# A change to a kernel

A Trainium2 kernel in raw Bass. Each change is traced through the code before it is run; then its result is given, and at the end why.

## The inputs

From the reference program:

~~~python
D_MODEL = 1024
BATCH = 1
SEQ = 256
DEPTH = 2
GRID_W = 64
CTX_LEN = 256
N_MIXERS = 2
N_HEADS = 16
N_KV_HEADS = 4
HEAD_DIM = D_MODEL // N_HEADS
GROUP = N_HEADS // N_KV_HEADS
Q_DIM = N_HEADS * HEAD_DIM
KV_DIM = N_KV_HEADS * HEAD_DIM
WINDOW = 128
BLOCK = 128
ROPE_THETA = 10000.0
ROPE_QUARTER = HEAD_DIM // 4
CONV_WIDTH = 3
D_FF = 2816
N_MOD = 9
RMS_EPS = 1e-6
NEG_INF = -1e30
HALF_STEP = 0.5
GROUP_WIDTH = 256
MIX_WIDTH = 4 * GROUP_WIDTH
Q_BLOCK = 128
EPS = 1e-6
A_HEADS = 4
A_HEAD_DIM = 64
IDX_HEADS = 8
IDX_DIM = 32
TOPK_MAX = 256
REL_BUCKETS = 32
REL_MAX_DIST = 128
B_HEADS = 4
B_KEY_DIM = 32
B_VAL_DIM = 64
B_GATE_RANK = 16
B_GATE_TAU = 16.0
B_CHUNK = 64
C_CHANNELS = 256
C_KERNEL = 31
D_HEADS = 4
D_Q_RANK = 256
D_KV_RANK = 128
D_NOPE = 64
D_ROPE = 32
D_V = 64
D_QK = D_NOPE + D_ROPE
IN_WIDTH = sum(IN_WIDTHS)
_drawn_inputs = setup_inputs
def setup_inputs(seed=0):
    out = dict(first_inputs(seed))
    for name, value in second_inputs(seed + 1).items():
        if name != "x":
            out[name + "_2"] = value
    return out
def setup_inputs(seed=0):
    import zlib
    import numpy as np
    out = dict(_drawn_inputs(seed))
    spreads = {}
    factors = {'attn_sink': 8.0,
     'a_q_norm_2': 8.0,
     'a_k_norm_2': 8.0,
     'b_gate_bias_2': 3.088,
     'b_out_norm_2': 3.081,
     'd_qa_norm_2': 8.0,
     'd_kva_norm_2': 4.753,
     'd_q_norm_2': 8.0,
     'd_k_norm_2': 8.0,
     'rel_bias_2': 2.851}
    for name, (base, spread) in spreads.items():
        noise = np.random.default_rng([zlib.crc32(name.encode()), seed]).standard_normal(out[name].shape)
        drawn = base * np.exp(spread * noise) if base else spread * noise
        out[name] = __import__('jax').numpy.asarray(drawn.astype(out[name].dtype))
    for name, factor in factors.items():
        out[name] = (out[name] * factor).astype(out[name].dtype)
    return out
~~~

## The kernel

This version passes the check below. Parts that the changes do not touch are left out, as marked.

~~~python
from contextlib import ExitStack
import numpy as np
import concourse.bass as bass
from concourse import mybir
F32 = mybir.dt.float32
F32R = mybir.dt.float32r
U32 = mybir.dt.uint32
ACT = mybir.ActivationFunctionType
ALU = mybir.AluOpType
AXX = mybir.AxisListType.X
P = 128
D = 1024
DC = D // P
T = 256
TT = T // P
DFF = 2816
FC = DFF // P
RING = 4
# ... lines 19 to 23 left out
C_A, C_G = 0, 2
B_Q, B_K, B_V, B_G, B_R = 4, 5, 6, 8, 9
D_Q, D_KV, D_PE = 11, 13, 14
A_Q, A_K, A_V, I_Q, I_K, I_W = 15, 17, 19, 21, 23, 24
N_IN = 25
# ... lines 29 to 31 left out
LEVELS = 6
# ... lines 33 to 113 left out
VEC = {}
# ... lines 115 to 124 left out
def build(nc, xin, wst, cvec, vecs, ctabs, attabs, mixtabs, bup, relb, onehot, out):
    es = ExitStack()
    with es:
        def sb(name, shape, dt=F32, ctx=es):
            return ctx.enter_context(nc.sbuf_tensor(name, shape, dt))
        sems = {}
        def S(name):
            if name not in sems:
# ... lines 133 to 138 stand in the diff
        gt = sb("gt", [P, 2, 2 * T])
        ut = sb("ut", [P, 2, 2 * T])
        sq = sb("sq", [P, 2, 2 * T])
        modb = sb("modb", [4, 512])
        rt = sb("rt", [P, 2 * T])
        rstd = sb("rstd", [P, 2 * T])
# ... lines 145 to 148 left out
        MOD = sb("MOD", [P, 2, NMOD * DC, 2])
        CA = sb("CA", [P, 2, 3, DC, 2])
        CG = sb("CG", [P, 2, 3, DC, 2])
        epsc = sb("epsc", [P, 1])
        zc = sb("zc", [P, 1])
        stepper = sb("stepper", [P, 4])
        ones, ident, bones64, ones96, permW, permD = (tabs[:, P * i:P * (i + 1)] for i in range(6))
# ... lines 156 to 159 left out
        esel = tabs[:, 6 * P + 3 * T:]
# ... lines 161 to 190 left out
        with ExitStack() as c1:
            AK = sb("AK", [P, 2, 2 * T], F32, c1)
            AV = sb("AV", [P, 2, 2 * T], F32, c1)
            AQ = sb("AQ", [P, DC, T], F32, c1)
# ... lines 195 to 203 left out
        with ExitStack() as c1:
            Z = sb("Z", [P, N_IN, T], F32, c1)
            mtab = sb("mtab", [P, mixtabs.shape[1]], F32, c1)
            sqm = sb("sqm", [P, 8, T], F32, c1)
            rm = sb("rm", [P, 8 * T], F32, c1)
            cnf = sb("cnf", [P, 3, T], F32, c1)
            cn_hi = sb("cn_hi", [P, 3, T], F32R, c1)
            cn_lo = sb("cn_lo", [P, 3, T], F32R, c1)
            with ExitStack() as c2:
                OB = sb("OB", [P, 2, T], F32, c2)
                G1, G2 = OB[:, 0, :], OB[:, 1, :]
                EB = sb("EB", [P, LEVELS + 2, T], F32, c2)
                QP = sb("QP", [P, LEVELS + 1, T], F32, c2)
                KP = sb("KP", [P, LEVELS + 1, T], F32, c2)
# ... lines 218 to 229 stand in the diff
                PR = lambda k: sqm[:, 4:8, :] if k % 2 else DV
                PTm = sb("PTm", [P, TT, 4, T], F32, c2)
                am = sb("am", [P, 2, 16], F32, c2)
        CD, SD, scanm = (mtab[:, T * i:T * (i + 1)] for i in range(3))
        levm = mtab[:, 3 * T:(3 + LEVELS + 1) * T].rearrange("p (l k) -> p l k", l=LEVELS + 1)
        bandW = atab[:, 0:4 * T].rearrange("p (b k) -> p b k", b=2)
# ... lines 236 to 239 left out
        ps = es.enter_context(nc.psum_tensor("ps", [P, 8, 512], F32))
        def unit(b, i, step=4):
            return b + step * i, b % 4, 16 * (b // 4 + 1) + 4 * step * i
        def split_hi(act, b, i=0, step=4):
            if isinstance(i, int) and b + step * i >= UNITS:
                return
            u, s, landed = unit(b, i, step)
            act.wait_ge(S(f"raw_landed{s}"), landed)
            act.activation(w_hi[:, s, :], raw[:, s, :], ACT.Copy).then_inc(S("hi_ready"), 1)
        def split_lo(dve, b, i=0, step=4):
# ... lines 250 to 253 left out
            dve.tensor_tensor(w_lo[:, s, :], raw[:, s, :], w_hi[:, s, :],
                              ALU.subtract).then_inc(S("lo_ready"), 1)
        def tile(pe, s, k, psum, hi, lo, start, stop):
            wh, wl = w_hi[:, s, P * k:P * (k + 1)], w_lo[:, s, P * k:P * (k + 1)]
            pe.matmul(psum, wh, hi, start=start, stop=False)
            pe.matmul(psum, wh, lo, start=False, stop=False)
            return pe.matmul(psum, wl, hi, start=False, stop=stop)
        def mod_unit(pe, b, i, step, q, m):
# ... lines 262 to 264 left out
            pe.wait_ge(S("lo_ready"), u + 1)
# ... lines 266 to 269 left out
            mm.then_inc(S("unit_done"), 1)
        def mod_evacuate(act, done, l, m, col):
            act.wait_ge(S("unit_done"), done)
            act.wait_ge(S("mod_stored"), 16 * m + 1)
            act.activation(modb[:, :], ps[0:4, 6, :], ACT.Copy).then_inc(S("mod_evac"), 1)
# ... lines 275 to 286 left out
        def mod_finish(dve, l):
# ... lines 288 to 295 left out
            for part in range(3):
                for v in range(2):
# ... lines 298 to 301 left out
                    ins = dve.scalar_tensor_tensor(CG[:, l, part, :, v], MOD[:, l, m + 2 * DC:m + 3 * DC, v],
                                                   1.0 if part == 1 else 0.5, vec[:, g + DC:g + 2 * DC],
                                                   ALU.mult, ALU.mult)
            ins.then_inc(S("coef_ready"), 1)
            dve.wait_ge(S("coef_ready"), l + 1)
        def in_unit(pe, b, i, bank, N, step=4, h=None, hi=h_hi, lo=h_lo):
            u, s, _ = unit(b, i, step)
            pe.wait_ge(S("lo_ready"), u + 1)
# ... lines 310 to 313 left out
            mm.then_inc(S("unit_done"), 1)
        def wait_y(eng, c, t):
            if t < DC - 1:
                eng.wait_ge(S("y_done"), (DC - 1) * (c["out"] - 1) + t + 1)
            else:
                eng.wait_ge(S("unit_done"), c["unit"])
# ... lines 320 to 344 left out
        def _(pe):
# ... lines 346 to 368 left out
            def out_pe(c, kind, follower):
# ... lines 370 to 394 left out
                if kind not in ("gu", "gu_mod"):
                    pe.wait_ge(S("gated"), c["hid"])
# ... lines 397 to 407 left out
            def conv_pe(c):
                N, b = c["N"], c["unit"]
                for n in range(DC):
                    if n >= 2:
                        pe.wait_ge(S("gated"), c["hid"] + n - 1)
# ... lines 413 to 420 left out
            def attn_pe(c):
# ... lines 422 to 427 left out
                for n in range(10):
                    src = AK[:, n, 0:T] if n < 2 else AQ[:, n - 2, :]
# ... lines 430 to 451 left out
                def values(n):
                    cc, hf = n // 4, n // 2 % 2
                    pe.wait_ge(S("w_pt"), n + 1)
                    if hf == 0 and cc >= 2:
                        pe.wait_ge(S("gated"), c["hid"] + cc - 1)
# ... lines 457 to 473 left out
            def mix_pe(c):
                b, l = c["unit"], c["l"]
                def need(name, per, k):
                    pe.wait_ge(S(name), per * l + k)
                for n in range(N_IN):
# ... lines 479 to 481 left out
                    if n == B_G + 2:
                        need("m_evac", N_IN, B_G + 1)
                        pe.matmul(ps[:, 4, 0:T], bupt[:, l, :], Z[0:16, B_G, :], start=True, stop=True).then_inc(S("b_gate"), 1)
# ... lines 485 to 489 left out
                    elif n == D_KV + 3:
# ... lines 491 to 493 left out
                        pe.matmul(ps[:, 6, T:2 * T], ones, sqm[:, 2, :], start=True, stop=True).then_inc(S("m_ss1"), 1)
                    elif n == A_K + 4:
                        need("m_sqa", 1, 1)
                        need("b_g", 1, 1)
                        need("b_vb", 2, 1)
                        for m in range(2):
                            mm = pe.matmul(ps[:, 4 + m, :], bones64,
# ... lines 501 to 515 stand in the diff
                    if n == 0:
                        need("b_vb", 2, 2)
                        need("i_w", 1, 1)
                    if n >= 2:
                        need("i_r", 16, n - 1)
                    pe.matmul(ps[:, 6 + n % 2, 0:P * (qb + 1)], Z[r, I_Q + h // 4, P * qb:P * (qb + 1)],
                              Z[r, I_K, 0:P * (qb + 1)], start=True, stop=True).then_inc(S("i_s"), 1)
                for v in range(LEVELS + 1):
                    if v >= 1:
                        need("b_at", LEVELS + 1, v)
                    for h in range(4):
                        r = slice(32 * h, 32 * h + 32)
                        for t in range(TT):
                            kk = KP[r, v, P * t:P * (t + 1)] if v < LEVELS else Z[r, B_K, P * t:P * (t + 1)]
                            qq = QP[r, v, P * t:P * (t + 1)] if v < LEVELS else Z[r, B_Q, P * t:P * (t + 1)]
# ... lines 531 to 539 stand in the diff
                            mm = pe.matmul(ps[:, 6, 0:T], ones, sqm[:, n, :], start=(n == 0), stop=(n == 1))
                        mm.then_inc(S("m_ssc"), 1)
                        need("m_rta", 1, 1)
                        for k in range(3):
                            r = slice(64 * (k % 2), 64 * (k % 2) + 64)
                            mm = pe.matmul(ps[:, (7, 4, 5)[k], 0:2 * P], kdT[r, k // 2, :], VB[r, k // 2, :],
# ... lines 546 to 549 left out
                for h in range(4):
                    for t in range(TT):
                        r = slice(64 * (h % 2), 64 * (h % 2) + 64)
                        pe.matmul(ps[r, 4, T * (h // 2) + P * t:T * (h // 2) + P * (t + 1)],
                                  VB[:, t, 64 * h:64 * h + 64], AT[:, h, P * t:P * (t + 1)], start=True, stop=True)
                for m in range(2):
                    for k in range(1, 4):
# ... lines 557 to 592 stand in the diff
                    for h in range(4):
                        mm = pe.transpose(ps[:, 4 + t, P * h:P * (h + 1)], DV[:, h, P * t:P * (t + 1)], ident)
                mm.then_inc(S("d_vt"), 1)
                for m in range(2):
                    for t in range(TT):
                        mm = pe.transpose(ps[:, 7, P * (2 * t + m):P * (2 * t + m + 1)], Z[:, A_V + m, P * t:P * (t + 1)],
                                          ident)
                mm.then_inc(S("a_vt"), 1)
                def scores(k):
                    qb = k % TT
# ... lines 603 to 609 stand in the diff
                        else:
                            r = slice(64 * (h % 2), 64 * (h % 2) + 64)
                            g, qq, kk = pair_slot(h), Z[r, A_Q + h // 2, :], Z[r, A_K + h // 2, :]
                        mm = pe.matmul(ps[:, 4 * (k % 2) + g // 2, T * (g % 2):T * (g % 2) + kc],
                                       qq[:, P * qb:P * (qb + 1)], kk[:, 0:kc], start=True, stop=True)
                    mm.then_inc(S("s_s"), 1)
# ... lines 616 to 623 left out
                def values(k):
                    qb = k % TT
                    need("s_pt", 4, k + 1)
                    for h in range(4):
                        r = slice(64 * (h % 2), 64 * (h % 2) + 64)
                        for t in range(qb + 1):
                            vv, g = (VT[:, t, h, 64:128], h) if k < TT else (VA[:, t, h // 2, r], pair_slot(h))
                            mm = pe.matmul(ps[r, 6 + k // TT, T * (h // 2) + P * qb:T * (h // 2) + P * (qb + 1)], vv,
# ... lines 632 to 637 stand in the diff
                turn(0)
                scores(2)
                turn(1)
                values(0)
                scores(3)
                turn(2)
# ... lines 644 to 675 left out
        def _(act):
            def root(c, N, scale):
                act.wait_ge(S("ss_done"), DC * (c["norm"] + 1))
                act.activation(rt[:, 0:N], ps[:, 4, 0:N], ACT.Sqrt, bias=epsc[:, 0:1],
                               scale=scale).then_inc(S("rt_ready"), 1)
            def square(c, N, n, src):
                if DC * c["norm"] + n - 1 > 0:
                    act.wait_ge(S("ss_done"), DC * c["norm"] + n - 1)
                act.activation(sq[:, n % 2, 0:N], src, ACT.Square).then_inc(S("sq_ready"), 1)
# ... lines 685 to 691 left out
            def pre_act(c):
# ... lines 693 to 697 left out
                for t in range(DC):
                    act.wait_ge(S("tn_ready"), c["h"] + t + 1)
                    for v, r in halves(N):
                        a, s = coef(c["coef"], t, v)
                        ins = act.activation(hf[:, t, r], tn[:, t, r], ACT.Identity, bias=s, scale=a)
                    ins.then_inc(S("hf_ready"), 1)
            def pre2_act(c):
                for t in range(DC):
# ... lines 706 to 711 left out
                    act.activation(h_hi[:, t, 0:T], xT[:, t, 0:T], ACT.Identity, scale=a).then_inc(S("h_hi_ready"), 1)
                root(c, T, 1.0 / D)
            def gu_act(c):
                N, b = c["N"], c["unit"]
                with act.Fori(0, FC // 2) as i:
                    for j in range(2):
# ... lines 718 to 720 left out
                        else:
                            act.wait_ge(S("unit_done"), b + 2 * j + 1 + 4 * i)
# ... lines 723 to 725 left out
            def gu_mod_act(c):
                N, b = c["N"], c["unit"]
                with act.Fori(0, FC // 2) as i:
                    for j in range(2):
                        split_hi(act, b + 4 * j + 2, i, 8)
                        act.wait_ge(S("unit_done"), b + 4 * j + 1 + 8 * i)
# ... lines 732 to 759 left out
            def conv_act(c):
                b = c["unit"]
                for n in range(DC):
# ... lines 763 to 765 left out
                    act.wait_ge(S("unit_done"), first + (3 if n < MOD_CONV else 2))
                    if n >= 2:
                        act.wait_ge(S("cu_ready"), n - 1)
                    act.activation(gt[:, n % 2, :], ps[:, 3 * (n % 2) + 1, :], ACT.Copy).then_inc(S("cg_ready"), 1)
# ... lines 770 to 772 left out
                    if n >= 2:
                        act.wait_ge(S("gated"), c["hid"] + n - 1)
                    w = VEC["convw"] + DC + n
                    act.activation(cy[:, n % 2, :, :], cu[:, n % 2, :, 1:T + 1], ACT.Copy,
                                   scale=vec[:, w:w + 1]).then_inc(S("cy_ready"), 1)
# ... lines 778 to 783 left out
            def attn_act(c):
                b = c["unit"]
                act.wait_ge(S("unit_done"), b)
                act.dma_start(atab[:, :], attabs).then_inc(S("atab_loaded"), 16)
                for n in range(12):
                    split_hi(act, b + n + 2)
                    act.wait_ge(S("unit_done"), b + n + 1)
                    dst = AK[:, n, :] if n < 2 else AV[:, n - 2, :] if n < 4 else AQ[:, n - 4, :]
                    act.activation(dst, ps[:, n % 4, 0:2 * T if n < 4 else T], ACT.Copy).then_inc(S("w_evac"), 1)
                act.wait_ge(S("w_vt"), 1)
                for n in range(2):
                    act.activation(VV[:, :, P * n:P * (n + 1)],
                                   ps[:, 5 + n, :].rearrange("p (t v) -> p t v", t=4), ACT.Copy).then_inc(S("w_vv"), 1)
                def pt(n):
# ... lines 798 to 801 left out
                    act.activation(PTw[:, hf, :, P * qb:P * (qb + 1)],
                                   ps[:, 2 + n % 2, :].rearrange("p (t q) -> p t q", t=4), ACT.Copy).then_inc(S("w_pt"), 1)
                for n in range(32):
# ... lines 805 to 811 left out
                    act.activation(aw[:, n % 2, 3:4], vec[:, sk:sk + 1], ACT.Exp,
                                   bias=aw[:, n % 2, 1:2]).then_inc(S("w_e"), 1)
# ... lines 814 to 816 left out
            def mix_act(c):
                b, l = c["unit"], c["l"]
                def need(name, per, k):
                    act.wait_ge(S(name), per * l + k)
                act.wait_ge(S("unit_done"), b)
                act.dma_start(mtab[:, :], mixtabs).then_inc(S("mtab_loaded"), 16)
                for n in range(N_IN):
                    split_hi(act, b + n + 2)
                    if n >= 6:
# ... lines 826 to 828 left out
                        for q in range(first, first + PER_CHUNK if n < N_IN - 1 else 2 * KTAPS):
                            need("c_tap", 2 * KTAPS, max(q - 3, 2))
                            act.activation(tap(q), hp[:, q % 2, q // 2:q // 2 + T], ACT.Copy,
                                           scale=vec[:, VEC[f"cw{l}"] + q:VEC[f"cw{l}"] + q + 1]).then_inc(S("c_prod"), 1)
                    if n == C_G + 2:
                        need("m_evac", N_IN, C_G + 2)
                        act.activation(Z[:, C_G:C_G + 2, :], Z[:, C_G:C_G + 2, :], ACT.Sigmoid).then_inc(S("c_sig"), 1)
                    elif n == 11:
                        need("b_vt", 1, 1)
                        act.activation(VB[:, :, :].rearrange("p a t -> p (a t)"), ps[:, 5, :], ACT.Copy).then_inc(S("b_vb"), 1)
                    elif n == 12:
# ... lines 840 to 842 left out
                        act.activation(G2, G2, ACT.Exp, scale=-1.0).then_inc(S("b_a"), 1)
                    elif n == 13:
                        need("b_a", 3, 2)
                        act.activation(G2, G2, ACT.Ln, bias=1.0).then_inc(S("b_a"), 1)
                    elif n == 15:
                        need("m_evac", N_IN, D_KV + 1)
                        act.activation(sqm[:, 0:3, :], Z[:, D_Q:D_Q + 3, :], ACT.Square).then_inc(S("m_sq1"), 1)
                    elif n == 16:
                        need("b_e", 1, 1)
                        act.activation(EB[:, :, :], EB[:, :, :], ACT.Exp, scale=1 / 16).then_inc(S("b_p"), 1)
                    elif n == 18:
                        need("m_ss1", 1, 1)
                        act.activation(rm[:, 0:T], ps[:, 6, 0:T], ACT.Sqrt, bias=epsc[:, 0:1], scale=1 / 256)
                        act.activation(rm[:, T:2 * T], ps[:, 6, T:2 * T], ACT.Sqrt, bias=epsc[:, 0:1],
                                       scale=1 / 128).then_inc(S("m_rt"), 1)
                    elif n == 20:
                        need("m_evac", N_IN, A_K + 2)
                        act.activation(sqm[:, 4:8, :], Z[:, A_Q:A_Q + 4, :], ACT.Square).then_inc(S("m_sqa"), 1)
                    elif n == 23:
# ... lines 862 to 867 stand in the diff
                need("b_kt", 1, 1)
                act.activation(kdT[:, :, :].rearrange("p a t -> p (a t)"), ps[:, 6, 0:2 * P], ACT.Copy).then_inc(S("b_vb"), 1)
                for n in range(16):
                    kc = P * (n // 8 + 1)
                    need("i_s", 16, n + 1)
                    if n >= 2:
                        need("i_a", 16, n - 1)
                    act.activation(RI(n)[:, 0:kc], ps[:, 6 + n % 2, 0:kc], ACT.Relu, scale=32 ** -0.5).then_inc(S("i_r"), 1)
                need("c_tap", 2 * KTAPS, 2 * KTAPS)
                act.activation(sqm[:, 0:2, :], hc[:, :, :], ACT.Square).then_inc(S("m_sqc"), 1)
                need("m_ssc", 1, 1)
                act.activation(rm[:, 6 * T:7 * T], ps[:, 6, 0:T], ACT.Sqrt, bias=epsc[:, 0:1],
# ... lines 880 to 907 stand in the diff
                                   ACT.Copy).then_inc(S("d_vt2"), 1)
                need("a_vt", 1, 1)
                act.activation(VA[:, :, :, :].rearrange("p t a v -> p (t a v)"), ps[:, 7, :], ACT.Copy).then_inc(S("a_vt2"), 1)
                def exponentials(k):
                    kc = P * (k % TT + 1)
                    m = am[:, k % 2, :]
                    need("s_nm", 4, k + 1)
                    for h in range(4):
                        ins = act.activation(PR(k)[:, h, 0:kc], LG(k)[:, h, 0:kc], ACT.Exp, bias=m[:, 4 + h:5 + h],
                                             accum_out=m[:, 8 + h:9 + h])
                    ins.then_inc(S("s_e"), 1)
                def turned(k):
# ... lines 920 to 923 left out
                    for t in range(qb + 1):
                        ins = act.activation(PTm[:, t, :, P * qb:P * (qb + 1)],
                                             ps[:, 2 + t, :].rearrange("p (h q) -> p h q", h=4), ACT.Copy)
                    ins.then_inc(S("s_pt"), 1)
# ... lines 928 to 943 left out
            act.activation(cs[:, :, 0:2], cv[:, :, :], ACT.Copy).then_inc(S("cs_ready"), 1)
            act.wait_ge(S("bias_rows"), 1)
            act.activation(sqb[:, :, :], ps[:, 1:5, 0:384], ACT.Copy).then_inc(S("bias_copied"), 1)
# ... lines 947 to 974 left out
        def _(dve):
            def recip(c, N):
                dve.wait_ge(S("rt_ready"), c["norm"] + 1)
                dve.reciprocal(rstd[:, 0:N], rt[:, 0:N]).then_inc(S("rstd_ready"), 1)
# ... lines 979 to 994 left out
                        dve.scalar_tensor_tensor(xT[:, t, 0:T], ps[:, out_bank(t), 0:T], c["update"], xT[:, t, 0:T],
                                                 ALU.mult, ALU.add).then_inc(S("x_ready"), 1)
# ... lines 997 to 1004 left out
            def gu_late_dve(c):
                b, hid = c["unit"], c["hid"]
                with dve.Fori(0, FC // 2) as i:
                    for j in range(2):
                        split_lo(dve, b + 2 * j + 2, i)
                        dve.wait_ge(S("unit_done"), b + 2 * j + 1 + 4 * i)
                        dve.tensor_tensor(gt[:, j, 0:T], ps[:, j, 0:T], rstd[:, 0:T], ALU.mult).then_inc(S("gate_scaled"), 1)
                        split_lo(dve, b + 2 * j + 3, i)
                        dve.wait_ge(S("unit_done"), b + 2 * j + 2 + 4 * i)
# ... lines 1014 to 1017 left out
                        dve.tensor_tensor(ut[:, j, 0:T], gt[:, j, 0:T], sq[:, j, 0:T], ALU.mult).then_inc(S("gated"), 1)
            def gu_dve(c):
                N, b, hid = c["N"], c["unit"], c["hid"]
# ... lines 1021 to 1029 left out
            def gu_mod_dve(c):
                N, b, hid = c["N"], c["unit"], c["hid"]
# ... lines 1032 to 1050 left out
            def post_dve(c):
                N = c["N"]
                l, part = c["coef"]
                for t in range(DC):
                    dve.wait_ge(S("sq_ready"), DC * c["norm"] + t + 1)
                    for v, r in halves(N):
                        ins = dve.tensor_scalar(gy[:, t, r], ps[:, out_bank(t), r], CG[:, l, part, t, v:v + 1], None, ALU.mult)
# ... lines 1058 to 1073 left out
            def conv_dve(c):
                b, hid = c["unit"], c["hid"]
# ... lines 1076 to 1101 left out
            def attn_dve(c):
                b, hid = c["unit"], c["hid"]
# ... lines 1104 to 1116 left out
                def top(n):
                    qb = n % 2
                    sk = VEC["sink"] + 2 * (n // 4) + n // 2 % 2
                    dve.wait_ge(S("w_s"), n + 1)
                    if n >= 2:
                        dve.wait_ge(S("w_e"), 2 * (n - 1))
                    dve.tensor_tensor(sw[:, n % 2, :], ps[:, SCORE_BANK[n % 4], :], bandW[:, qb, :], ALU.add).then_inc(S("w_sb"), 1)
                    dve.wait_ge(S("w_sb"), n + 1)
                    dve.tensor_reduce(aw[:, n % 2, 0:1], sw[:, n % 2, :], AXX, ALU.max).then_inc(S("w_mx"), 1)
                    dve.wait_ge(S("w_mx"), n + 1)
                    dve.tensor_scalar(aw[:, n % 2, 1:2], aw[:, n % 2, 0:1], vec[:, sk:sk + 1], -1.0, ALU.max,
                                      ALU.mult).then_inc(S("w_nm"), 1)
                def norm(n):
# ... lines 1130 to 1133 left out
                    dve.reciprocal(aw[:, n % 2, 5:6], aw[:, n % 2, 4:5]).then_inc(S("w_rec"), 1)
# ... lines 1135 to 1139 left out
                def head_out(cc):
                    dve.wait_ge(S("w_pv"), 2 * cc + 2)
                    dve.wait_ge(S("ulo_ready"), hid + cc + 1)
                    dve.tensor_copy(ut[:, cc % 2, 0:T], ps[:, 4 + cc % 2, 0:T]).then_inc(S("gated"), 1)
# ... lines 1144 to 1151 left out
            def mix_dve(c):
                b, l, hid = c["unit"], c["l"], c["hid"]
                V = lambda name, i=0: vec[:, VEC[f"{name}{l}"] + i:VEC[f"{name}{l}"] + i + 1]
                def need(name, per, k):
                    dve.wait_ge(S(name), per * l + k)
                step = [S_STEP[0]]
                def then(ins):
                    ins.then_inc(S("dve_step"), 1)
                    step[0] += 1
                    dve.wait_ge(S("dve_step"), step[0])
                bb = EB[:, LEVELS, :]
                for n in range(N_IN):
                    split_lo(dve, b + n + 2)
                    dve.wait_ge(S("unit_done"), b + n + 1)
                    if n == B_Q:
                        dve.scalar_tensor_tensor(Z[:, n, :], ps[:, n % 4, 0:T], 32 ** -0.5, rstd[:, 0:T], ALU.mult,
                                                 ALU.mult).then_inc(S("m_evac"), 1)
                    else:
                        dve.tensor_tensor(Z[:, n, :], ps[:, n % 4, 0:T], rstd[:, 0:T], ALU.mult).then_inc(S("m_evac"), 1)
# ... lines 1171 to 1175 left out
                    elif n == 11:
                        need("b_gate", 1, 1)
                        dve.tensor_scalar(G1, ps[:, 4, 0:T], V("bg"), None, ALU.add).then_inc(S("b_g"), 1)
# ... lines 1179 to 1186 left out
                    elif n == 15:
# ... lines 1188 to 1195 left out
                        dve.tensor_tensor(EB[:, LEVELS + 1, :].rearrange("p (n s) -> p n s", s=64),
                                          w[:, :, 63:64].broadcast_to([P, 4, 64]), w, ALU.subtract).then_inc(S("b_e"), 1)
# ... lines 1198 to 1201 left out
                    elif n == 18:
                        dve.tensor_tensor(KP[:, 0:LEVELS, :], Z[:, B_K:B_K + 1, :].broadcast_to([P, LEVELS, T]),
                                          EB[:, 0:LEVELS, :], ALU.mult)
                        dve.tensor_tensor(KP[:, LEVELS, :], Z[:, B_K, :], EB[:, LEVELS + 1, :], ALU.mult).then_inc(S("b_qk"), 1)
# ... lines 1206 to 1208 left out
                    elif n == 21:
                        for m in range(3):
                            r = rm[:, T:2 * T] if m == 2 else rm[:, 0:T]
                            g = V("dkva") if m == 2 else V("dqa", m)
                            ins = dve.scalar_tensor_tensor(cnf[:, m, :], Z[:, D_Q + m, :], g, r, ALU.mult, ALU.mult)
                        then(ins)
                    elif n == 22:
                        then(dve.tensor_copy(cn_hi[:, :, :], cnf[:, :, :]))
                        dve.tensor_tensor(cn_lo[:, :, :], cnf[:, :, :], cn_hi[:, :, :], ALU.subtract).then_inc(S("d_cn"), 1)
# ... lines 1218 to 1227 left out
                def topk_rounds(qb, rounds):
                    kc = P * (qb + 1)
                    k0 = P if qb == 0 else 0
                    if rounds[0] == 0:
                        then(dve.tensor_tensor(SCI(qb)[:, 0:kc], SCI(qb)[:, 0:kc], caus1[:, k0:k0 + kc], ALU.mult))
                        then(dve.tensor_tensor(WK(0)[:, 0:kc], SCI(qb)[:, 0:kc], caus0[:, k0:k0 + kc], ALU.add))
                    for it in rounds:
                        then(dve.max(m8[:, it % 2, :], WK(it % 2)[:, 0:kc]))
                        then(dve.match_replace(WK(1 - it % 2)[:, 0:kc], m8[:, it % 2, :], WK(it % 2)[:, 0:kc], -3.3e38))
                def topk_bias(qb):
                    kc = P * (qb + 1)
                    k0 = P if qb == 0 else 0
# ... lines 1240 to 1254 stand in the diff
                        then(ins)
                        for k in (1, 2):
                            e = EB[:, LEVELS, 64 * k + 63:64 * k + 64]
                            dve.scalar_tensor_tensor(ST[:, k, :], ST[:, k - 1, :], e, ST[:, k, :], ALU.mult,
                                                     ALU.add).then_inc(S("b_s"), 1)
                            need("b_s", 2, k)
                        need("c_rt", 1, 1)
                        then(dve.reciprocal(rm[:, 6 * T:7 * T], rm[:, 6 * T:7 * T]))
                        for ch in range(2):
# ... lines 1264 to 1281 stand in the diff
                    dve.tensor_copy(ut[:, ch, 0:T], hc[:, ch, :]).then_inc(S("gated"), 1)
# ... lines 1283 to 1314 stand in the diff
                    then(dve.tensor_tensor(dt1[0:96, :, :], ps[0:96, 2 * n:2 * n + 2, :].rearrange("p a (b t) -> p (a b) t", b=2),
                                           SD[0:96, :].unsqueeze(1).broadcast_to([96, 4, T]), ALU.mult))
                    then(dve.tensor_tensor(x[0:96, :, :], x[0:96, :, :], CD[0:96, :].unsqueeze(1).broadcast_to([96, 4, T]),
                                           ALU.mult))
                    dve.tensor_tensor(x[0:96, :, :], x[0:96, :, :], dt1[0:96, :, :], ALU.add).then_inc(S("d_r"), 1)
                    need("d_r", 2, n + 1)
                def top(k):
                    qb = k % TT
                    kc, k0 = P * (qb + 1), P * (1 - qb)
                    lg, m = LG(k)[:, :, 0:kc], am[:, k % 2, :]
                    need("s_s", 4, k + 1)
                    b0 = 4 * (k % 2)
                    src = ps[:, b0:b0 + 2, :].rearrange("p a (b t) -> p (a b) t", b=2)[:, :, 0:kc]
                    if k < TT:
                        then(dve.scalar_tensor_tensor(lg, src, 96 ** -0.5, caus0[:, k0:k0 + kc].unsqueeze(1).broadcast_to([P, 4, kc]),
                                                      ALU.mult, ALU.add))
                    else:
                        then(dve.scalar_tensor_tensor(lg, src, 0.125, biasA[:, :, k0:k0 + kc], ALU.mult, ALU.add))
                        then(dve.tensor_tensor(lg, lg, BI(qb)[:, 0:kc].unsqueeze(1).broadcast_to([P, 4, kc]), ALU.add))
                    then(dve.tensor_reduce(m[:, 0:4], lg, AXX, ALU.max))
                    dve.tensor_scalar(m[:, 4:8], m[:, 0:4], -1.0, None, ALU.mult).then_inc(S("s_nm"), 1)
                def normalise(k):
                    kc, m = P * (k % TT + 1), am[:, k % 2, :]
                    need("s_e", 4, k + 1)
                    then(dve.reciprocal(m[:, 12:16], m[:, 8:12]))
                    for h in range(4):
                        ins = dve.tensor_scalar(PR(k)[:, h, 0:kc], PR(k)[:, h, 0:kc], m[:, 12 + h:13 + h], None, ALU.mult)
                    ins.then_inc(S("s_p"), 1)
                def values_out(a):
                    need("s_pv", 4, 2 * a + 2)
                    for ch in range(2):
                        dve.wait_ge(S("ulo_ready"), hid + 4 + 2 * a + ch + 1)
# ... lines 1347 to 1355 stand in the diff
                S_STEP[0] = step[0]
            dve.memset(epsc[:, :], EPS)
            dve.memset(zc[:, :], 0.0).then_inc(S("init"), 1)
            dve.wait_ge(S("small_loaded"), 96)
            dve.tensor_copy(rbb[:, :, :], rl[:, :].unsqueeze(2).broadcast_to([32, 4, P])).then_inc(S("rbb_ready"), 1)
            dve.wait_ge(S("cs_ready"), 1)
# ... lines 1362 to 1391 left out
        def _(pool):
# ... lines 1393 to 1421 left out
            def split_hidden(c, k, par, N, hi, lo):
                pool.wait_ge(S("gated"), c["hid"] + k + 1)
                pool.tensor_copy(hi[:, k, 0:N], ut[:, par, 0:N]).then_inc(S("uhi_ready"), 1)
                pool.wait_ge(S("uhi_ready"), c["hid"] + k + 1)
# ... lines 1426 to 1600 left out
~~~

## The check

Each version is built for the chip and then run in the instruction-level simulator with its race detector on. The run must end, and the outputs must be finite and agree with the reference within bounds. A version can fail by a data race, a semaphore race, a deadlock, NaN or inf, wrong values, a read of memory that it has not written, or a refusal by the build. The simulator fills memory that was never written with NaN and refuses most reads of bytes that still belong to an earlier tile.

## Change 1, to the kernel above

~~~diff
--- before.py
+++ after.py
@@ -133,6 +133,9 @@
                 sems[name] = es.enter_context(nc.semaphore(name))
             return sems[name]
         xT = sb("xT", [P, DC, 2 * T])
+        with ExitStack() as c1:
+            z_hi = sb("z_hi", [P, DC, 2 * T], F32, c1)
+            z_lo = sb("z_lo", [P, DC, 2 * T], F32, c1)
         h_hi = sb("h_hi", [P, DC, 2 * T], F32R)
         h_lo = sb("h_lo", [P, DC, 2 * T], F32R)
         w_hi = sb("w_hi", [P, RING, D], F32R)
@@ -218,12 +221,10 @@
                 AT = sb("AT", [P, 4, T], F32, c2)
                 kdT = sb("kdT", [P, TT, P], F32, c2)
                 VB = sb("VB", [P, TT, 2 * P], F32, c2)
-                ST = sqm[:, 5:8, :]
+                ST = Z[:, C_A:C_A + 3, :]
             with ExitStack() as c2:
-                DQ = sb("DQ", [P, 4, T], F32, c2)
-                DK = sb("DK", [P, 4, T], F32, c2)
-                DV = sb("DV", [P, 4, T], F32, c2)
-                dt1 = sb("dt1", [P, 4, T], F32, c2)
+                DQ, DK, DV, dt1 = z_hi[:, 0:4, T:], z_hi[:, 4:8, T:], z_lo[:, 0:4, T:], z_lo[:, 4:8, T:]
+                sb("past_OB", [P, 2, T], F32, c2)
                 VA = sb("VA", [P, TT, 2, P], F32, c2)
                 VT = sb("VT", [P, TT, 4, P], F32, c2)
                 LG = lambda k: sqm[:, 0:4, :] if k % 2 else dt1
@@ -501,15 +502,20 @@
                                            sqm[:, 4 + 2 * m:6 + 2 * m, :].rearrange("p a t -> p (a t)"),
                                            start=True, stop=True)
                         mm.then_inc(S("m_ssa"), 1)
-                need("m_evac", N_IN, N_IN)
-                for t in range(TT):
-                    mm = pe.transpose(ps[:, 7, 8 * t:8 * t + 8], Z[0:8, I_W, P * t:P * (t + 1)], ident[0:8, 0:8])
-                mm.then_inc(S("i_wt"), 1)
-                need("b_qk", 1, 1)
+                need("d_cn", 1, 1)
+                pe.wait_ge(S("lo_ready"), b + N_IN + 1)
+                need("m_rta", 1, 1)
                 need("m_rt", 1, 1)
-                for t in range(TT):
-                    mm = pe.transpose(ps[:, 6, P * t:P * (t + 1)], KP[:, LEVELS, P * t:P * (t + 1)], ident)
-                mm.then_inc(S("b_kt"), 1)
+                for h in range(4):
+                    for k in range(2):
+                        mm = tile(pe, (b + N_IN) % RING, 4 * k + h, ps[:, 4 + h // 2, T * (h % 2):T * (h % 2 + 1)], cn_hi[:, k, :],
+                                  cn_lo[:, k, :], k == 0, k == 1)
+                mm.then_inc(S("unit_done"), 1)
+                pe.wait_ge(S("lo_ready"), b + N_IN + 2)
+                for h in range(4):
+                    mm = tile(pe, (b + N_IN + 1) % RING, h, ps[:, 6 + h // 2, T * (h % 2):T * (h % 2 + 1)], cn_hi[:, 2, :],
+                              cn_lo[:, 2, :], True, True)
+                mm.then_inc(S("unit_done"), 1)
                 def index_head(n):
                     qb, h = n // 8, n % 8
                     r = slice(32 * (h % 4), 32 * (h % 4) + 32)
@@ -531,9 +537,27 @@
                             mm = pe.matmul(ps[:, h, P * t:P * (t + 1)], kk, qq, start=True, stop=True)
                             if (h, t) == (3, TT - 1):
                                 mm.then_inc(S("b_lv"), 1)
-                            if v < TT:
-                                index_head(8 * v + TT * h + t)
-                    if v == TT:
+                            if 1 <= v <= TT:
+                                index_head(8 * (v - 1) + TT * h + t)
+                    if v == 0:
+                        need("m_evac", N_IN, N_IN)
+                        need("d_e", 4, 2)
+                        for t in range(TT):
+                            mm = pe.transpose(ps[:, 7, 8 * t:8 * t + 8], Z[0:8, I_W, P * t:P * (t + 1)], ident[0:8, 0:8])
+                        mm.then_inc(S("i_wt"), 1)
+                        need("b_qk", 1, 1)
+                        for t in range(TT):
+                            mm = pe.transpose(ps[:, 6, P * t:P * (t + 1)], KP[:, LEVELS, P * t:P * (t + 1)], ident)
+                        mm.then_inc(S("b_kt"), 1)
+                    elif v == LEVELS - 1:
+                        need("d_sq", 1, 1)
+                        need("c_rt", 1, 1)
+                        for h in range(4):
+                            mm = pe.matmul(ps[:, 6, :].rearrange("p (a t) -> p a t", a=2), esel[0:96, 96 - 32 * h:224 - 32 * h],
+                                           sqm[0:96, :, :].rearrange("p (a h) t -> p h a t", a=2)[:, h], start=(h == 0),
+                                           stop=(h == 3))
+                        mm.then_inc(S("d_ss"), 1)
+                    elif v == TT + 1:
                         need("i_r", 16, 16)
                         need("m_sqc", 1, 1)
                         for n in range(2):
@@ -557,36 +581,19 @@
                         mm = pe.matmul(ps[:, 5, T * m + 64 * k:T * m + 64 * (k + 1)], ST[:, k - 1, P * m:P * (m + 1)],
                                        QP[:, LEVELS, 64 * k:64 * (k + 1)], start=True, stop=True)
                 mm.then_inc(S("b_o"), 1)
-                need("b_sq", 1, 1)
-                pe.matmul(ps[:, 6, :], bones64, sqm[:, 0:2, :].rearrange("p a t -> p (a t)"), start=True,
-                          stop=True).then_inc(S("b_ss"), 1)
-                need("d_cn", 1, 1)
-                pe.wait_ge(S("lo_ready"), b + N_IN + 1)
-                for h in range(4):
-                    for k in range(2):
-                        mm = tile(pe, (b + N_IN) % RING, 4 * k + h, ps[:, h // 2, T * (h % 2):T * (h % 2 + 1)], cn_hi[:, k, :],
-                                  cn_lo[:, k, :], k == 0, k == 1)
-                mm.then_inc(S("unit_done"), 1)
-                pe.wait_ge(S("lo_ready"), b + N_IN + 2)
-                for h in range(4):
-                    mm = tile(pe, (b + N_IN + 1) % RING, h, ps[:, 2 + h // 2, T * (h % 2):T * (h % 2 + 1)], cn_hi[:, 2, :],
-                              cn_lo[:, 2, :], True, True)
-                mm.then_inc(S("unit_done"), 1)
-                need("d_sq", 1, 1)
-                for h in range(4):
-                    mm = pe.matmul(ps[:, 0, :].rearrange("p (a t) -> p a t", a=2), esel[0:96, 96 - 32 * h:224 - 32 * h],
-                                   sqm[0:96, :, :].rearrange("p (a h) t -> p h a t", a=2)[:, h], start=(h == 0),
-                                   stop=(h == 3))
-                mm.then_inc(S("d_ss"), 1)
                 need("d_rr", 1, 1)
                 for h in range(4):
                     mm = pe.matmul(ps[0:96, h, :], ones[32 * h:32 * h + 1, 0:96], rm[32 * h:32 * h + 1, 0:2 * T],
                                    start=True, stop=True)
                 mm.then_inc(S("d_rb"), 1)
+                need("b_sq", 1, 1)
+                need("d_rt", 1, 1)
+                pe.matmul(ps[:, 6, :], bones64, sqm[:, 0:2, :].rearrange("p a t -> p (a t)"), start=True,
+                          stop=True).then_inc(S("b_ss"), 1)
                 need("d_n", 2, 2)
                 for n in range(4):
-                    src = (DQ if n < 2 else DK)[0:96, 2 * (n % 2):2 * (n % 2) + 2, :].rearrange("p a t -> p (a t)")
-                    mm = pe.matmul(ps[0:96, n, :], permD[0:96, 0:96], src, start=True, stop=True)
+                    src = (DQ if n < 2 else DK)[0:96, 2 * (n % 2):2 * (n % 2) + 2, :]
+                    mm = pe.matmul(ps[0:96, n, :].rearrange("p (a t) -> p a t", a=2), permD[0:96, 0:96], src, start=True, stop=True)
                 mm.then_inc(S("d_perm"), 1)
                 need("d_e", 4, 4)
                 for t in range(TT):
@@ -603,7 +610,7 @@
                     kc = P * (qb + 1)
                     if k >= 2:
                         need("s_nm", 4, k - 1)
-                        need("a_n", 1, 1)
+                        need("a_n", 2, 2)
                     for h in range(4):
                         if k < TT:
                             g, qq, kk = h, DQ[0:96, h, :], DK[0:96, h, :]
@@ -632,6 +639,7 @@
                                            PTm[:, t, g, P * qb:P * (qb + 1)], start=(t == 0), stop=(t == qb))
                     mm.then_inc(S("s_pv"), 1)
                 need("d_r", 2, 2)
+                need("b_rt", 1, 1)
                 scores(0)
                 need("d_vt2", 2, 2)
                 scores(1)
@@ -862,6 +870,15 @@
                         need("m_ssa", 1, 1)
                         act.activation(rm[:, 2 * T:6 * T], ps[:, 4:6, :].rearrange("p a t -> p (a t)"), ACT.Sqrt,
                                        bias=epsc[:, 0:1], scale=1 / 64).then_inc(S("m_rta"), 1)
+                act.wait_ge(S("unit_done"), b + N_IN + 2)
+                act.activation(DQ[:, :, :], ps[:, 4:6, :].rearrange("p a (b t) -> p (a b) t", b=2), ACT.Copy).then_inc(S("d_e"), 1)
+                act.activation(DV[:, :, :], ps[:, 6:8, :].rearrange("p a (b t) -> p (a b) t", b=2), ACT.Copy).then_inc(S("d_e"), 1)
+                act.activation(DK[0:64, :, :], ps[0:64, 6:8, :].rearrange("p a (b t) -> p (a b) t", b=2),
+                               ACT.Copy).then_inc(S("d_e"), 1)
+                act.activation(DK[64:96, :, :], Z[64:96, D_PE, :].unsqueeze(1).broadcast_to([32, 4, T]),
+                               ACT.Copy).then_inc(S("d_e"), 1)
+                split_hi(act, b + N_IN + 2)
+                split_hi(act, b + N_IN + 3)
                 need("i_wt", 1, 1)
                 act.activation(iw[:, :, :].rearrange("p a t -> p (a t)"), ps[:, 7, 0:16], ACT.Copy,
                                scale=8 ** -0.5).then_inc(S("i_w"), 1)
@@ -880,28 +897,18 @@
                                scale=1 / 256).then_inc(S("c_rt"), 1)
                 need("c_n", 1, 1)
                 act.activation(hc[:, :, :], hc[:, :, :], ACT.Silu).then_inc(S("c_silu"), 1)
+                need("d_e", 4, 4)
+                act.activation(sqm[0:96, 0:4, :], DQ[0:96, :, :], ACT.Square)
+                act.activation(sqm[0:96, 4:8, :], DK[0:96, :, :], ACT.Square).then_inc(S("d_sq"), 1)
+                need("d_ss", 1, 1)
+                act.activation(rm[:, 0:2 * T], ps[:, 6, :], ACT.Sqrt, bias=epsc[:, 0:1], scale=1 / 96).then_inc(S("d_rt"), 1)
                 need("b_o", 1, 1)
                 act.activation(OB[:, :, :].rearrange("p a t -> p (a t)"), ps[:, 4, :], ACT.Copy).then_inc(S("b_oc"), 1)
                 need("b_oi", 1, 1)
                 act.activation(sqm[:, 0:2, :], OB[:, :, :], ACT.Square).then_inc(S("b_sq"), 1)
                 need("b_ss", 1, 1)
-                act.activation(rm[:, 0:2 * T], ps[:, 6, :], ACT.Sqrt, bias=epsc[:, 0:1], scale=1 / 64).then_inc(S("b_rt"), 1)
+                act.activation(rm[:, 6 * T:8 * T], ps[:, 6, :], ACT.Sqrt, bias=epsc[:, 0:1], scale=1 / 64).then_inc(S("b_rt"), 1)
                 act.activation(Z[:, B_R:B_R + 2, :], Z[:, B_R:B_R + 2, :], ACT.Silu).then_inc(S("b_silu"), 1)
-                act.wait_ge(S("gated"), c["hid"] + 4)
-                act.wait_ge(S("unit_done"), b + N_IN + 2)
-                act.activation(DQ[:, :, :], ps[:, 0:2, :].rearrange("p a (b t) -> p (a b) t", b=2), ACT.Copy).then_inc(S("d_e"), 1)
-                act.activation(DV[:, :, :], ps[:, 2:4, :].rearrange("p a (b t) -> p (a b) t", b=2), ACT.Copy).then_inc(S("d_e"), 1)
-                act.activation(DK[0:64, :, :], ps[0:64, 2:4, :].rearrange("p a (b t) -> p (a b) t", b=2),
-                               ACT.Copy).then_inc(S("d_e"), 1)
-                act.activation(DK[64:96, :, :], Z[64:96, D_PE, :].unsqueeze(1).broadcast_to([32, 4, T]),
-                               ACT.Copy).then_inc(S("d_e"), 1)
-                split_hi(act, b + N_IN + 2)
-                split_hi(act, b + N_IN + 3)
-                need("d_e", 4, 4)
-                act.activation(sqm[0:96, 0:4, :], DQ[0:96, :, :], ACT.Square)
-                act.activation(sqm[0:96, 4:8, :], DK[0:96, :, :], ACT.Square).then_inc(S("d_sq"), 1)
-                need("d_ss", 1, 1)
-                act.activation(rm[:, 0:2 * T], ps[:, 0, :], ACT.Sqrt, bias=epsc[:, 0:1], scale=1 / 96).then_inc(S("d_rt"), 1)
                 need("d_vt", 1, 1)
                 for t in range(TT):
                     act.activation(VT[:, t, :, :], ps[:, 4 + t, :].rearrange("p (h v) -> p h v", h=4),
@@ -1240,15 +1247,24 @@
                     then(dve.tensor_scalar(SEL[:, 0:kc], WK(0)[:, 0:kc], -3.3e38, None, ALU.is_equal))
                     then(dve.tensor_tensor(SEL[:, 0:kc], SEL[:, 0:kc], caus1[:, k0:k0 + kc], ALU.mult))
                     then(dve.tensor_scalar(BI(qb)[:, 0:kc], SEL[:, 0:kc], 1.0, -NEG, ALU.subtract, ALU.mult))
-                need("i_w", 1, 1)
+                def sparse_norm(n):
+                    r = slice((2 + 2 * n) * T, (4 + 2 * n) * T)
+                    then(dve.reciprocal(rm[:, r], rm[:, r]))
+                    z = Z[:, A_Q + 2 * n:A_Q + 2 * n + 2, :]
+                    dve.scalar_tensor_tensor(z, z, V("ak") if n else V("aq"), rm[:, r].rearrange("p (a t) -> p a t", a=2),
+                                             ALU.mult, ALU.mult).then_inc(S("a_n"), 1)
                 for v in range(LEVELS + 1):
-                    if v < TT:
-                        for n in range(8 * v, 8 * v + 8):
+                    if v == 0:
+                        need("m_rta", 1, 1)
+                        sparse_norm(0)
+                    elif v <= TT:
+                        need("i_w", 1, 1)
+                        for n in range(8 * (v - 1), 8 * v):
                             index_add(n)
-                    elif v == 2:
+                    elif v == 3:
                         need("c_tap", 2 * KTAPS, 2 * KTAPS)
                         topk_rounds(0, range(0, 4))
-                    elif v == 3:
+                    elif v == 4:
                         need("b_st", 1, 1)
                         for k in range(3):
                             ins = dve.tensor_tensor(ST[:, k, :], ps[:, (7, 4, 5)[k], 0:2 * P], bmask, ALU.mult)
@@ -1264,18 +1280,17 @@
                             ins = dve.scalar_tensor_tensor(hc[:, ch, :], hc[:, ch, :], V("cn", ch), rm[:, 6 * T:7 * T],
                                                            ALU.mult, ALU.mult)
                         ins.then_inc(S("c_n"), 1)
-                    elif v == 4:
+                    elif v == 5:
                         topk_rounds(0, range(4, 8))
                         topk_bias(0)
-                    elif v == 5:
+                    elif v == 6:
                         topk_rounds(1, range(0, 4))
-                    elif v == 6:
-                        topk_rounds(1, range(4, 8))
-                        topk_bias(1)
                     need("b_lv", LEVELS + 1, v + 1)
                     need("b_at", LEVELS + 1, v) if v else need("b_zero", 1, 1)
                     mask = levm[:, v:v + 1, :].bitcast(U32).broadcast_to([P, 4, T])
                     dve.copy_predicated(AT[:, :, :], mask, ps[:, 0:4, 0:T]).then_inc(S("b_at"), 1)
+                need("d_rt", 1, 1)
+                dve.reciprocal(rm[:, 0:2 * T], rm[:, 0:2 * T]).then_inc(S("d_rr"), 1)
                 need("c_silu", 1, 1)
                 for ch in range(2):
                     dve.wait_ge(S("ulo_ready"), hid + ch + 1)
@@ -1283,32 +1298,22 @@
                 need("b_oc", 1, 1)
                 dve.tensor_tensor(OB[:, :, 64:T], OB[:, :, 64:T], ps[:, 5, :].rearrange("p (a t) -> p a t", a=2)[:, :, 64:T],
                                   ALU.add).then_inc(S("b_oi"), 1)
+                need("d_rb", 1, 1)
+                for n, x in enumerate((DQ, DK)):
+                    dve.scalar_tensor_tensor(x[0:96, :, :], x[0:96, :, :], (V("dk") if n else V("dq"))[0:96, :],
+                                             ps[0:96, 0:4, T * n:T * (n + 1)], ALU.mult, ALU.mult).then_inc(S("d_n"), 1)
                 need("b_rt", 1, 1)
                 need("b_oi", 1, 1)
-                then(dve.reciprocal(rm[:, 0:2 * T], rm[:, 0:2 * T]))
+                then(dve.reciprocal(rm[:, 6 * T:8 * T], rm[:, 6 * T:8 * T]))
                 then(dve.scalar_tensor_tensor(OB[:, :, :], OB[:, :, :], V("bo"),
-                                              rm[:, 0:2 * T].rearrange("p (a t) -> p a t", a=2), ALU.mult, ALU.mult))
+                                              rm[:, 6 * T:8 * T].rearrange("p (a t) -> p a t", a=2), ALU.mult, ALU.mult))
                 need("b_silu", 1, 1)
                 for ch in range(2):
                     dve.wait_ge(S("ulo_ready"), hid + 2 + ch + 1)
                     dve.tensor_tensor(ut[:, ch, 0:T], OB[:, ch, :], Z[:, B_R + ch, :], ALU.mult).then_inc(S("gated"), 1)
                 dve.wait_ge(S("gated"), hid + 4)
-                need("m_rta", 1, 1)
-                then(dve.reciprocal(rm[:, 2 * T:6 * T], rm[:, 2 * T:6 * T]))
-                for n in range(2):
-                    ins = dve.scalar_tensor_tensor(Z[:, A_Q + 2 * n:A_Q + 2 * n + 2, :], Z[:, A_Q + 2 * n:A_Q + 2 * n + 2, :],
-                                                   V("ak") if n else V("aq"),
-                                                   rm[:, (2 + 2 * n) * T:(4 + 2 * n) * T].rearrange("p (a t) -> p a t", a=2),
-                                                   ALU.mult, ALU.mult)
-                ins.then_inc(S("a_n"), 1)
                 split_lo(dve, b + N_IN + 2)
                 split_lo(dve, b + N_IN + 3)
-                need("d_rt", 1, 1)
-                dve.reciprocal(rm[:, 0:2 * T], rm[:, 0:2 * T]).then_inc(S("d_rr"), 1)
-                need("d_rb", 1, 1)
-                for n, x in enumerate((DQ, DK)):
-                    dve.scalar_tensor_tensor(x[0:96, :, :], x[0:96, :, :], (V("dk") if n else V("dq"))[0:96, :],
-                                             ps[0:96, 0:4, T * n:T * (n + 1)], ALU.mult, ALU.mult).then_inc(S("d_n"), 1)
                 need("d_n", 2, 2)
                 need("d_perm", 1, 1)
                 for n, x in enumerate((DQ, DK)):
@@ -1347,9 +1352,15 @@
                         dve.tensor_copy(ut[:, ch, 0:T], ps[:, 6 + a, T * ch:T * (ch + 1)]).then_inc(S("gated"), 1)
                 dve.wait_ge(S("bias_loaded"), 16)
                 top(0)
-                for k in range(1, 4):
-                    top(k)
-                    normalise(k - 1)
+                sparse_norm(1)
+                top(1)
+                normalise(0)
+                topk_rounds(1, range(4, 8))
+                topk_bias(1)
+                top(2)
+                normalise(1)
+                top(3)
+                normalise(2)
                 normalise(3)
                 values_out(0)
                 values_out(1)
~~~

### Trace

1. The diff in order:
- Allocation: `z_hi`, `z_lo` are opened and closed before `h_hi`, `h_lo`.
- Buffers: `ST` moves to `Z[:, 0:3]`. `DQ/DK/DV/dt1` become columns `T:` of `z_hi/z_lo`. `past_OB` pads before `VA`, `VT`.
- PE: the two latent units move ahead of the level loop, into banks 4-7. The index-weight and `kdT` transposes move after level 0, index heads shift to levels 1-2, `d_ss` moves to level 5 in bank 6, and `b_ss` comes after `d_rb`. `a_n` counts to 2, and a `b_rt` wait is added before `scores(0)`.
- ACT: the four `d_e` copies and two `split_hi` move up, squares and root move before `b_o`, and `b_rt` uses `rm[6T:8T]`.
- DVE: `sparse_norm` is split, level work shifts by one, and the last top-k rounds move between the score blocks.

2. Who owns the bytes of `DQ`? `z_hi` and `h_hi` both have `DC * 2T` fp32 words per partition and both start after `xT`, as do `z_lo` and `h_lo` next. The views use only columns `T:2T`. The mixer width is `T`, and `h_hi[:, t, 0:T]` is what the narrow path writes. The halves are disjoint, and the first write of `DQ` is the ACT copy after `unit_done` reaches `b + 27`.

3. Overlay in `c2`, in units of T words: OB 0-2, EB 2-10, QP 10-17, KP 17-24. New: pad 0-2, VA 2-4, VT 4-8, PTm 8-16. `VA` and `VT` overwrite EB, and `PTm` overwrites EB and QP. ACT writes `VT` after its own `need("b_o", 1, 1)`, and b_o is PE's last read of QP. DVE's EB read at level 4 precedes the later `b_at` increments. OB remains alive and is covered by the pad, so the removed wait on `gated` hid+4 is not missed there.

4. Are weight units b+25 and b+26 ready when moved? The input loop splits `b + n + 2` for n = 0, 12, 24, that is b+2, b+14, b+26. PE waits `lo_ready` at b+26 and then b+27, which are those two units. `d_cn` comes from n == 22. ACT then splits b+27 and b+28, whose slots last held b+23 and b+24; its wait for `unit_done` b+27 covers both.

5. Banks 4-7 before the moved units: banks 4 and 5 were read by the `m_rta` square root, and bank 6 by `m_rt`. Both are awaited. Bank 7's earlier use is in left-out lines, so no claim is made about it.

6. After the units, ACT issues four copies in this order:
- `DQ` from `ps[:, 4:6, :]`, d_e = 1.
- `DV` from `ps[:, 6:8, :]`, d_e = 2.
- `DK[0:64]` from `ps[0:64, 6:8, :]`, d_e = 3.
- `DK[64:96]` from `Z`, d_e = 4.

So the last reader of banks 6 and 7 is the third copy.

7. Who next writes banks 6 and 7? Level 0 on PE writes banks 0-3 only, its index heads being guarded by `1 <= v`. Then come `need("m_evac", N_IN, N_IN)`, `need("d_e", 4, 2)`, and `pe.transpose(ps[:, 7, 8 * t:8 * t + 8], ...)` for t = 0, 1. With l = 0 the wait passes at d_e = 2, when the `DV` copy has completed. The `DK` copy is then starting or running: 4T = 1024 elements on 64 partitions, over banks 6 and 7.

8. Could another wait cover the third copy? `m_evac` is DVE's. The next one, `need("b_qk", 1, 1)`, comes from DVE at n == 18 and guards the transposes into bank 6, also read by that copy. `lo_ready` came from DVE before the copies. PE's earlier waits `m_rta` and `m_rt` are older ACT increments. Nothing PE awaits at this point implies d_e = 3. For l = 1 the wait is 4 + 2 = 6, and the third copy makes it 7: the same gap.

9. Are the bytes shared? The transpose of `Z[0:8, I_W, ...]` writes 128 partitions of bank 7, columns 0-15, and the copy reads partitions 0-63 of bank 7, all columns. Columns 0-15 belong to head 2 of `DK`. Same bytes, and same bank and quadrants 0 and 1. The Trainium skill's PSUM page says that two engines on one bank and quadrant at once collide, and asks for a semaphore guard by bank and quadrant. Here the read and the write are unordered.

10. Would ACT's in-order queue help? It orders the copies against each other, not against PE. PE is free once the second copy signals. If level 0 on PE were slow, the timing might hide the overlap, but no semaphore orders the pair.

11. Level order for a cycle: DVE level 0 waits `m_rta` and `b_lv` 1; PE reaches level 0 without `i_w`. After level 0 PE gives `i_wt`, ACT gives `i_w`, and DVE level 1 takes it. The `d_ss` step at level 5 needs `d_sq`, behind `c_n` from DVE level 4 and `b_at` counts PE already waits for. No cycle appears.

12. Late order: `sparse_norm(0)` runs before level 0 and `sparse_norm(1)` after `top(0)`. PE's `scores(2)` waits `a_n` 2, and DVE reaches that without `scores(2)`. `rm[4T:6T]` is untouched between, as the new roots use 0-2T and 6T-8T. `b_ss` into bank 6 waits `d_rt`, the reader of `d_ss`. The placement of `RI`, `WK`, `SCI` is left out, so their overlap with `sqm` and `Z` cannot be judged.

13. Weighing: allocation, weight ring and level order close on printed waits. One access does not: PE's write of bank 7, and then of bank 6, released by `d_e` 2 while the `DK` copy that makes it 3 still reads both banks. It occurs in the first mixer pass, before any output depends on it. The forecast is a data race on PSUM, with a corrupted `DK` as the milder symptom.

Verdict before the run: it fails with a data race (chance of passing: 5 in 100).

### Result

The version failed with a data race.

~~~text
PsumBankConflict: PSUM bank conflict (core 0): PE WRITE(ps) and the earlier DVE READ(ps) both use PSUM bank 0, partitions 0-31, and nothing orders them: the earlier instruction is DVE instruction #1328 and engine PE is only synchronized with DVE instructions through #1327.
Prior Instruction I-12494 : DVE TensorTensor wait:S[unit_done]>=551 out=[dt.float32@Z_set+6144:[[6400, 128], [1, 256]]] in=[dt.float32@ps_set:[[4096, 128], [1, 256]], dt.float32@rstd_set:[[512, 128], [1, 256]]] op=AluOpType.mult  update:S[m_evac]++1
Current Instruction I-5248 :  PE Matmult out=[dt.float32@ps_set:[[4096, 128], [1, 128]]] in=[dt.float32@QP_set:[[1792, 32], [1, 128]], dt.float32@KP_set:[[1792, 32], [1, 128]]] start_tensor_calc=True stop_tensor_calc=True tile_size=(32, 128) tile_position=(0, 0) 
  Fi
~~~

## Trying a fix

The message sets the DVE read of bank 0, which writes `Z` under `m_evac`, against a PE matmul of `QP` and `KP` into bank 0: level 0. For n = 24, n % 4 is 0, and DVE issues `split_lo` before that read. The `lo_ready` count b + 27 therefore reaches only the split, #1327, and not #1328. The change moved `need("m_evac", N_IN, N_IN)` from before the levels to after level 0, removing the only cover. Step 7 notes both without drawing this. The wait must return before level 0; placed after the latent units, it leaves their move intact. `b_qk` stays covered, as n = 18 precedes that split. Steps 6 to 9 find the same slip on banks 6 and 7: `d_e` 2 precedes the third copy, so 3 is needed.

~~~diff
--- before.py
+++ after.py
@@ -517,4 +517,5 @@
                               cn_lo[:, 2, :], True, True)
                 mm.then_inc(S("unit_done"), 1)
+                need("m_evac", N_IN, N_IN)
                 def index_head(n):
                     qb, h = n // 8, n % 8
@@ -541,6 +542,5 @@
                                 index_head(8 * (v - 1) + TT * h + t)
                     if v == 0:
-                        need("m_evac", N_IN, N_IN)
-                        need("d_e", 4, 2)
+                        need("d_e", 4, 3)
                         for t in range(TT):
                             mm = pe.transpose(ps[:, 7, 8 * t:8 * t + 8], Z[0:8, I_W, P * t:P * (t + 1)], ident[0:8, 0:8])
~~~

PE now starts level 0 only after all 25 evacuations, and writes banks 7 and 6 only after the third `d_e` copy. Neither wait closes a cycle: DVE's last evacuation needs `unit_done` b + 25, given in the input loop, and ACT's copies need b + 27, given before the levels. The remaining risk is a second fault hidden by the first, chiefly in the unprinted places of `RI`, `WK` and `SCI` beside `sqm` and `Z`. Chance of passing: 76 in 100.

The patched version passed the check.

The run confirms that the two waits together satisfy the check; the patched version was not run on a chip. Restoring `m_evac` before level 0 cures the reported race, and the latent units keep their early place. PE gives up starting level 0 before the last evacuation is done. The `d_e` count of 3 follows from the printed copies, but no run tested that hunk alone. The printed lines show no other place to mend.

## Why change 1 failed

The rule, from the message and the Trainium skill's PSUM page, is that two engines on one bank and quadrant need a semaphore between them. Before the change, `need("m_evac", N_IN, N_IN)` stood ahead of every level matmul and counted the last evacuation itself.

A chip is exposed too: the page describes collisions with wrong data, and PE could overwrite the `I_W` projection unread. Only the 12 matmuls of the second moved unit stand between the `lo_ready` wait and level 0, and none of them waits for the last evacuation.

The trace in hindsight. The forecast of a data race on PSUM came true, but by another pair of accesses. The trace blamed `need("d_e", 4, 2)` and banks 6 and 7; step 7 wrote that level 0 "writes banks 0-3 only" and never asked who last read bank 0.

Step 13 is false in "One access does not": at least two do not, the level-0 write of bank 0 being another.

The `d_e` gap of steps 6 to 10 holds against the code, but no run shows it; the patched version waits for 3 there. Steps 5 and 12 left bank 7's earlier use and the placement of `RI`, `WK`, `SCI` open on left-out lines; the patched version passed the check with both unchanged.

To carry over. When a wait moves past a block of matmuls, list for each PSUM bank that block writes the last access by another engine, and find a remaining wait that can pass only after that access has completed. The wait may count the access itself or a later instruction ordered after it, as the `lo_ready` wait does for `b_qk`; a count that is reached one instruction earlier is no cover.
